# A change to a kernel

A Trainium2 kernel in raw Bass. Each change is traced through the code before it is run; then its result is given, and at the end why.

## The inputs

From the reference program:

~~~python
D_MODEL = 1024
BATCH = 1
SEQ = 512
DEPTH = 1
N_HEADS = 8
HEAD_DIM = 64
V_DIM = 2 * HEAD_DIM
QK_WIDTH = N_HEADS * 2 * HEAD_DIM
ATTN_WIDTH = N_HEADS * V_DIM
Q_BLOCK = 128
SSM_WIDTH = D_MODEL // 2
SSM_GROUP = 16
SSM_GROUPS = SSM_WIDTH // SSM_GROUP
SSM_STATE = 64
DT_MIN = 1e-3
DT_MAX = 1e-1
D_FF = 4 * D_MODEL
N_BUCKETS = 32
MAX_DISTANCE = 128
EPS = 1e-6
IN_WIDTH = 2 * QK_WIDTH + ATTN_WIDTH + SSM_WIDTH + 2 * D_MODEL
SPLITS = [QK_WIDTH, 2 * QK_WIDTH, 2 * QK_WIDTH + ATTN_WIDTH,
          2 * QK_WIDTH + ATTN_WIDTH + SSM_WIDTH,
          2 * QK_WIDTH + ATTN_WIDTH + SSM_WIDTH + D_MODEL]
kernel_name = 'hybrid_diffattn_s5_gated_block'
~~~

The reference program's inputs, by name, type and shape:

~~~text
x: float32 [1, 512, 1024]
g_mix: float32 [1, 1024]
w_in: float32 [1, 1024, 5632]
lambda_q1: float32 [1, 64]
lambda_k1: float32 [1, 64]
lambda_q2: float32 [1, 64]
lambda_k2: float32 [1, 64]
subln_g: float32 [1, 128]
rel_bias: float32 [32, 8]
ssm_a_re: float32 [1, 32, 64]
ssm_a_im: float32 [1, 32, 64]
ssm_log_dt: float32 [1, 32]
ssm_b_re: float32 [1, 32, 64, 16]
ssm_b_im: float32 [1, 32, 64, 16]
ssm_c_re: float32 [1, 32, 16, 64]
ssm_c_im: float32 [1, 32, 16, 64]
ssm_d: float32 [1, 512]
w_glu: float32 [1, 512, 2048]
w_out: float32 [1, 1024, 1024]
g_mlp: float32 [1, 1024]
w1: float32 [1, 1024, 4096]
w2: float32 [1, 4096, 1024]
g_final: float32 [1024]
~~~

## The kernel

This version passes the check below. Parts that the changes do not touch are left out, as marked.

~~~python
import math
from contextlib import ExitStack
import numpy as np
import concourse.bass as bass
from concourse import mybir
from concourse.alu_op_type import AluOpType as ALU
ACT = mybir.ActivationFunctionType
F32 = mybir.dt.float32
F32R = mybir.dt.float32r
P = 128
SEQ, D_MODEL = 512, 1024
N_HEADS, HEAD_DIM, V_DIM = 8, 64, 128
SSM_WIDTH, SSM_GROUP, SSM_GROUPS, SSM_STATE = 512, 16, 32, 64
# ... lines 14 to 18 left out
TOK = SEQ // P
KT = D_MODEL // P
UT = SSM_WIDTH // P
PAIRS = SSM_GROUPS // 2
CHUNK = 8
CHUNKS = SEQ // CHUNK
TAPS = 2 * CHUNK - 1
BIAS_W = 640
SKEW = 32
BLOCKS = N_HEADS * TOK
RING = 4
# ... lines 30 to 41 left out
def bucket_onehot():
    rel = SEQ - 1 - np.arange(BIAS_W)
# ... lines 44 to 49 left out
def build(nc, x, g_mix, w_in, lambda_q1, lambda_k1, lambda_q2, lambda_k2, subln_g, rel_bias,
# ... lines 51 to 54 left out
    at = {"next": base}
    def sb(name, shape, dt=F32, offset=None):
        size = 4 * int(np.prod(shape[1:]))
        if offset is None:
            offset = at["next"]
            at["next"] += (size + 31) // 32 * 32
        at[name] = offset
        return nc.alloc_sbuf_tensor_at(name, list(shape), dt, offset=offset)
    def sem(name):
        return ctx.enter_context(nc.semaphore(name))
    ident = sb("ident", [P, P])
    hT_hi = sb("hT_hi", [P, KT, SEQ], F32R)
    hT_lo = sb("hT_lo", [P, KT, SEQ], F32R)
    raw = sb("raw", [P, RING, 1024])
    w_hi = sb("w_hi", [P, RING, 1024], F32R)
    w_lo = sb("w_lo", [P, RING, 1024], F32R)
    mixA = sb("mixA", [P, TOK, D_MODEL])
    V = sb("V", [P, TOK, D_MODEL])
    u_sb = sb("u_sb", [P, TOK, SSM_WIDTH])
    u_nat = sb("u_nat", [P, CHUNK, PAIRS, SSM_GROUP])
    BT = sb("BT", [P, PAIRS, 2, P])
# ... lines 76 to 83 stand in the diff
    mag = sb("mag", [P, 5, PAIRS])
    powers = sb("powers", [P, CHUNK + 1, 2, PAIRS])
    pw = sb("pw", [P, 2, 2, PAIRS])
    pwt = sb("pwt", [P, 4, 4, PAIRS])
    mag8 = sb("mag8", [P, 3, PAIRS])
    eye16 = sb("eye16", [P, SSM_GROUP])
    cols = sb("cols", [P, 2 * KT + UT])
    gsub = sb("gsub", [P, V_DIM])
    ssq = sb("ssq", [P, TOK, N_HEADS])
    rsub = sb("rsub", [P, TOK, N_HEADS])
    ms = sb("ms", [P, 3, 2, TOK])
    rstd = sb("rstd", [P, 3, TOK])
    rstd2 = sb("rstd2", [P, TOK])
    mx = sb("mx", [P, 2, 2])
    nmx = sb("nmx", [P, 2, 2])
    sums = sb("sums", [P, 2, 2])
    rinv = sb("rinv", [P, 8, 2])
    cfac = sb("cfac", [P, 2, 1])
    nlam = sb("nlam", [P, 4])
    osq = sb("osq", [P, V_DIM])
# ... lines 104 to 110 stand in the diff
    c_pk = sb("c_pk", [P, 2, PAIRS, SSM_GROUP], offset=pt + 16384)
    oneh = sb("oneh", [N_BUCKETS, BIAS_W], offset=pt + 18432)
    frow = sb("frow", [N_HEADS, BIAS_W], offset=pt + 20992)
    cols_nat = sb("cols_nat", [2 * KT + UT, P], offset=pt + 23552)
    E_re = sb("E_re", [P, PAIRS, CHUNKS], offset=pt)
    E_im = sb("E_im", [P, PAIRS, CHUNKS], offset=pt + 4096)
    bbd = sb("bbd", [P, 2, PAIRS, 32], offset=pt + 8192)
    decay = sb("decay", [P, PAIRS, CHUNKS], offset=pt + 12288)
    lamv = sb("lamv", [P, 2, 2, HEAD_DIM], offset=at["BT"])
    rb = sb("rb", [N_BUCKETS, N_HEADS], offset=at["BT"] + 1024)
    dtt = sb("dtt", [PAIRS, 2, 2], offset=at["BT"] + 1088)
    BL = sb("BL", [P, PAIRS, 2, CHUNK, SSM_GROUP], offset=at["mixA"])
    bt = sb("bt", [P, 4, PAIRS, SSM_GROUP], offset=at["S"])
    Bb = sb("Bb", [P, 2, PAIRS, SSM_GROUP], offset=at["S"] + 4096)
# ... lines 125 to 130 stand in the diff
    y_rows = sb("y_rows", [P, TOK, PAIRS, 2, SSM_GROUP], offset=at["u_sb"])
    em = sb("em", [P, 2, PAIRS, CHUNKS // 2], offset=pt + 16384)
    rt = sb("rt", [P, 4, PAIRS * CHUNKS], offset=at["CL"])
    CLx = sb("CLx", [P, 2, PAIRS, CHUNK * SSM_GROUP], offset=at["u_sb"])
    Sx = sb("Sx", [P, 2, PAIRS, CHUNKS], offset=at["CL"] + 8192)
    y_sb = sb("y_sb", [P, CHUNK, PAIRS, SSM_GROUP], offset=at["CL"])
# ... lines 137 to 143 stand in the diff
    raw2 = sb("raw2", [P, RING, 1024], offset=at["u_sb"])
    T1_w = sb("T1_w", [P, 2, 1024], offset=at["UTc"])
    xg = sb("xg", [P, TOK, 512], offset=at["UTc"])
    fa_hi = sb("fa_hi", [P, 7, TILES, 256], F32R, offset=at["mixA"])
    fa_lo = sb("fa_lo", [P, 7, TILES, 256], F32R, offset=at["S"])
    fr = sb("fr", [P, 2, SEQ], offset=at["mixA"] + 28672)
    diag = sb("diag", [P, TOK, P], offset=at["mixA"] + 28672)
    ones = sb("ones", [P, P], offset=at["mixA"] + 28672 + 2048)
    fs = sb("fs", [P, 2, 2, SEQ], offset=at["CL"])
    gfin = sb("gfin", [P, D_MODEL], offset=at["CL"] + 8192)
    fsum = sb("fsum", [P, 4, 256], offset=at["CL"] + 12288)
    whole = sb("whole", [P, 2, SEQ], offset=at["CL"] + 12288)
    junk = sb("junk", [P, 512], offset=at["wT"])
    rows_rstd = sb("rows_rstd", [P, SEQ], offset=at["wT"] + 2048)
    ps = ctx.enter_context(nc.psum_tensor("ps", [P, 8, 512], F32))
    g1_col, g2_col, d_col = cols[:, 0:KT], cols[:, KT:2 * KT], cols[:, 2 * KT:2 * KT + UT]
    u_dram = nc.dram_tensor("u_dram", [SEQ, SSM_WIDTH], F32, kind="Internal").ap()
    y_dram = nc.dram_tensor("y_dram", [SEQ, SSM_WIDTH], F32, kind="Internal").ap()
    taps_dram = nc.dram_tensor("taps_dram", [SSM_WIDTH, TAPS * SSM_GROUP], F32, kind="Internal").ap()
    frow_dram = nc.dram_tensor("frow_dram", [N_HEADS, SKEW, BIAS_W], F32, kind="Internal").ap()
    x_in = [sem(f"x_in{t}") for t in range(TOK)]; cols_in = sem("cols_in"); x_again = sem("x_again")
    out_stored = sem("out_stored")
    raw2_in = [sem(f"raw2_in{i}") for i in range(RING)]
    diag_set = sem("diag_set"); rstd_spread = sem("rstd_spread"); rows_rstd_set = sem("rows_rstd_set")
    f_sum = sem("f_sum"); t1_in = sem("t1_in"); t1_sum = sem("t1_sum"); t2_sum = sem("t2_sum"); t3_sum = sem("t3_sum"); t4_sum = sem("t4_sum"); plus_done = sem("plus_done"); whole_set = sem("whole_set"); p1_joined = sem("p1_joined"); p6_joined = sem("p6_joined")
    c12_joined = sem("c12_joined"); p7_joined = sem("p7_joined"); c22_joined = sem("c22_joined"); c21_joined = sem("c21_joined")
    consts_in = sem("consts_in"); prm_in = sem("prm_in"); gfin_in = sem("gfin_in")
    frow_out = sem("frow_out"); frow_done = sem("frow_done"); frow_mm = sem("frow_mm")
    bias_in = [sem(f"bias_in{i}") for i in range(2)]
    raw_in = [sem(f"raw_in{i}") for i in range(RING)]
    w_hi_done = sem("w_hi_done"); w_lo_done = sem("w_lo_done"); unit_used = sem("unit_used")
    ident_set = sem("ident_set"); tiles_set = sem("tiles_set")
    x_squared = sem("x_squared"); x_sq = sem("x_sq"); ms_sum = sem("ms_sum")
    scale_ready = sem("scale_ready"); x_rt = sem("x_rt"); x_rstd = sem("x_rstd"); x_scaled = sem("x_scaled")
    turned = sem("turned"); hT_hi_done = sem("hT_hi_done"); hT_lo_done = sem("hT_lo_done")
    u_ready = sem("u_ready"); u_copied = sem("u_copied")
    nat_ready = sem("nat_ready"); nat_copied = sem("nat_copied"); nat_added = sem("nat_added")
    gates_done = sem("gates_done"); zt_used = sem("zt_used")
    cols_turned = sem("cols_turned"); cols_copied = sem("cols_copied")
    prep = sem("prep"); lam_dots = sem("lam_dots"); args_ready = sem("args_ready")
    prm_ready = sem("prm_ready"); prm_copied = sem("prm_copied"); prep_act = sem("prep_act")
    prm_turned = sem("prm_turned")
    bb_done = sem("bb_done"); bb_spread = sem("bb_spread"); spread_set = sem("spread_set"); c_turned = sem("c_turned"); c_packed = sem("c_packed")
    u_stored = sem("u_stored"); u_loaded = sem("u_loaded"); u_paired = sem("u_paired"); ut_turned = sem("ut_turned"); ut_copied = sem("ut_copied")
    BL_done = sem("BL_done"); bt_turned = sem("bt_turned"); bt_copied = sem("bt_copied"); CL_done = sem("CL_done")
    taps_mm = sem("taps_mm"); taps_set = sem("taps_set"); taps_stored = sem("taps_stored"); toep_in = sem("toep_in")
    drive_mm = sem("drive_mm"); drive_read = sem("drive_read"); states_done = sem("states_done")
    CL_kept = sem("CL_kept"); CL_crossed = sem("CL_crossed"); S_turned = sem("S_turned")
# ... lines 192 to 198 stand in the diff
    o_gated = sem("o_gated"); rsub_step = sem("rsub_step"); mixed_done = sem("mixed_done")
    f_relu = sem("f_relu"); f_hi_done = sem("f_hi_done")
    f_sq = sem("f_sq"); f_lo_done = sem("f_lo_done"); out_ready = sem("out_ready"); gained = sem("gained")
    rows_gained = sem("rows_gained"); last_gained = sem("last_gained"); row2_ready = sem("row2_ready"); out_ready_hi = sem("out_ready_hi")
    block = ctx.enter_context(nc.Block())
    def col_unit(w, c0):
        return w[:, c0:c0 + P].rearrange("(k p) n -> p k n", p=P)
    def row_unit(w, r0, c0):
        return w[r0:r0 + 2 * P, c0:c0 + 512].rearrange("(k p) n -> p k n", p=P)
    def unit_source(u):
        if u < U_V:
            return row_unit(w_in, 256 * u, COL_U)
        if u < U_GA:
            return row_unit(w_in, 256 * ((u - U_V) % 4), COL_V + 512 * ((u - U_V) // 4))
        if u < U_QK:
            return row_unit(w_in, 256 * ((u - U_GA) % 4), COL_GA + 512 * ((u - U_GA) // 4))
        if u < U_GS:
# ... lines 216 to 227 left out
    def down_source(c, m):
        x, y = ((0, 0), (0, 1), (1, 1), (1, 0))[m // 2]
        r0 = 1024 * c + 512 * (m % 2)
        rows = w2[r0:r0 + 512, 512 * y:512 * y + 512].rearrange("(k x p) n -> x p k n", x=2, p=P)
        return rows[x]
# ... lines 233 to 257 left out
    def product_done(eng, c, j, t):
        if t == 0:
            eng.wait_ge(nat_ready, NATS + PRODUCTS * c + turn_of(c, j) + 1)
        else:
            eng.wait_ge(unit_used, product_unit(c, j, 1) + 1)
    def last_unit(c):
        if c < 2:
            return U_V + 4 * c + 3
        if c < 4:
            return U_GA + 4 * (c - 2) + 3
        if c < 6:
            return U_GS + 4 * (c - 4) + 3
        if c < 10:
            return U_GLU + 2 * (c - 6) + 1
        return U_OUT + 4 * (c - 10) + 3
    def qk_bank(v):
# ... lines 274 to 280 stand in the diff
        return ps[:, bank, c0:c0 + P * (i + 1)]
    def paired(n):
        return n < TOK * (N_HEADS - 1)
# ... lines 284 to 290 stand in the diff
        return (6, 7, 4, 5)[n]
    def turn_y_bank(k):
        return (5, 6, 7, 4)[k]
    def turn_bank(g, k):
        if g == 2 and k >= 4:
            return k - 4
        return (B_T + k) % 8 if g == 0 else B_T + k % 4
    def wait_rows(eng, c, t):
        if t < TOK - 1:
            eng.wait_ge(nat_ready, (TOK - 1) * c + t + 1)
        else:
            eng.wait_ge(unit_used, last_unit(c) + 1)
    @block.sync
    def _(sp):
        for t in range(TOK):
            sp.dma_start(mixA[:, t, :], x[0, P * t:P * t + P, :]).then_inc(x_in[t], 16)
        def load_raw(u):
            if u >= RING:
                sp.wait_ge(w_lo_done, u - RING + 1)
            dst = raw[:, u % RING, :]
            src = unit_source(u)
            sp.dma_start(dst.rearrange("p (k n) -> p k n", k=src.shape[1]), src).then_inc(raw_in[u % RING], 16)
        def load_bias(h):
            if h >= 2:
                sp.wait_ge(score_read, 2 * TOK * (h - 1))
# ... lines 316 to 318 left out
            for p0 in range(0, P, SKEW):
                src = bass.AP(frow_dram.tensor, h * SKEW * BIAS_W + P - 1 - p0, [[BIAS_W - 1, SKEW], [1, SEQ]])
                sp.dma_start(bias[p0:p0 + SKEW, h % 2, :], src).then_inc(bias_in[h % 2], 16)
        for u in range(RING):
            load_raw(u)
        for src, dst in ((ssm_log_dt[0].rearrange("(i two) -> i two", two=2), dtt[:, 0, :]),
                         (ssm_a_re[0].rearrange("(i two) s -> i (two s)", two=2), prm[:, 0, :]),
                         (ssm_a_im[0].rearrange("(i two) s -> i (two s)", two=2), prm[:, 1, :])):
            sp.dma_start(dst, src).then_inc(prm_in, 16)
        for src, dst in ((bass.AP(subln_g.tensor, 0, [[0, P], [1, V_DIM]]), gsub[:, :]),
                         (bass.AP(lambda_q1.tensor, 0, [[0, P], [1, HEAD_DIM]]), lamv[:, 0, 0, :]),
                         (bass.AP(lambda_k1.tensor, 0, [[0, P], [1, HEAD_DIM]]), lamv[:, 0, 1, :]),
                         (bass.AP(lambda_q2.tensor, 0, [[0, P], [1, HEAD_DIM]]), lamv[:, 1, 0, :]),
                         (bass.AP(lambda_k2.tensor, 0, [[0, P], [1, HEAD_DIM]]), lamv[:, 1, 1, :]),
# ... lines 333 to 339 left out
            sp.dma_start(dst, src).then_inc(consts_in, 16)
        def load_u():
            sp.wait_ge(u_stored, 16)
            for g2 in range(2):
                src = bass.AP(u_dram.tensor, 256 * g2, [[CHUNK * SSM_WIDTH, CHUNKS], [SSM_WIDTH, CHUNK], [1, 256]])
                dst = u_nat[64 * g2:64 * g2 + 64, :, :, :].rearrange("p t i h -> p t (i h)")
                sp.dma_start(dst, src).then_inc(u_loaded, 16)
        def store_taps():
            sp.wait_ge(taps_set, 2 * UT)
            sp.dma_start(taps_dram.rearrange("(b p) n -> p b n", p=P), taps[:, :, :]).then_inc(taps_stored, 16)
        def load_toep():
# ... lines 351 to 353 left out
            for t in range(CHUNK):
                src = bass.AP(taps_dram.tensor, SSM_GROUP * (CHUNK - 1 - t),
                              [[row, SSM_GROUP], [SSM_GROUP * row, SSM_GROUPS], [1, P]])
                sp.dma_start(toep[SSM_GROUP * t:SSM_GROUP * t + SSM_GROUP, :, :], src).then_inc(toep_in, 16)
# ... lines 358 to 361 left out
        def turn_states():
            sp.wait_ge(states_done, 2)
            for g2 in range(2):
                for ri in range(2):
                    sp.dma_start(Sx[64 * ri:64 * ri + 64, g2, :, :], S[64 * g2:64 * g2 + 64, ri, :, :]).then_inc(S_turned, 16)
        def move_y():
            sp.wait_ge(y_copied, UT)
            for g2 in range(2):
                dst = bass.AP(y_dram.tensor, 256 * g2, [[CHUNK * SSM_WIDTH, CHUNKS], [SSM_WIDTH, CHUNK], [1, 256]])
                src = y_sb[64 * g2:64 * g2 + 64, :, :, :].rearrange("p t i h -> p t (i h)")
                sp.dma_start(dst, src).then_inc(y_stored, 16)
# ... lines 373 to 375 left out
        for u in range(RING, U_MLP):
# ... lines 377 to 394 left out
            if U_QK + 6 <= u < U_QK + 6 + 2 * (N_HEADS - 2) and u % 2 == 0:
                load_bias((u - U_QK - 6) // 2 + 2)
            if u == U_OUT:
                sp.wait_ge(y_mm, UT)
# ... lines 399 to 401 left out
        def load_block(m, src):
            landed = raw_in[m] if m < RING else raw2_in[m - RING]
            sp.dma_start(raw_slot(m).rearrange("p (k n) -> p k n", k=src.shape[1]), src).then_inc(landed, 16)
        for c in range(CHUNKS_FF):
            for n in range(UPS):
                if c == 0 and n < RING:
                    sp.wait_ge(w_lo_done, U_MLP + n - RING + 1)
                elif c == 0:
                    sp.wait_ge(y_turned, UT)
# ... lines 411 to 439 left out
    def _(pool):
# ... lines 441 to 448 left out
        for u in range(U_V):
            pool.wait_ge(w_hi_done, u + 1)
            nc.gpsimd.tensor_tensor(w_lo[:, u % RING, :], raw[:, u % RING, :],
                                    w_hi[:, u % RING, :].bitcast(F32), ALU.subtract).then_inc(w_lo_done, 1)
# ... lines 453 to 494 left out
    def _(act):
        def col(src):
            return src.rearrange("(k p) -> k p", p=P)
        act.wait_ge(tiles_set, 2)
        nc.scalar.activation(osq[:, 0:1], eps_t[:, :], ACT.Sqrt)
        for src, dst in ((col(g_mix[0]), cols_nat[0:KT, :]), (col(g_mlp[0]), cols_nat[KT:2 * KT, :]),
                         (col(ssm_d[0]), cols_nat[2 * KT:, :])):
            act.dma_start(dst, src).then_inc(cols_in, 16)
# ... lines 503 to 510 left out
        nc.scalar.activation(cols[:, :], ps[:, turn_bank(0, KT - 1), 0:2 * KT + UT],
# ... lines 512 to 553 left out
        def copy_c():
            for ri in range(2):
                act.wait_ge(c_turned, ri + 1)
                for g2 in range(2):
                    rows = slice(64 * g2, 64 * g2 + 64)
                    src = ps[rows, 4 + ri, :].rearrange("p (t j g h) -> p (t j) g h", t=UT, g=2, h=SSM_GROUP)
                    nc.scalar.activation(c_pk[rows, ri, :, :], src[:, :, g2, :], ACT.Identity).then_inc(c_packed, 1)
        def copy_ut():
            for n in range(UT):
# ... lines 563 to 565 left out
        def keep_cl():
            act.wait_ge(CL_done, 2)
            for g2 in range(2):
                rows = slice(64 * g2, 64 * g2 + 64)
                nc.scalar.activation(CLx[rows, g2, :, :], CL[rows, g2, :, 1:CHUNK + 1, :].rearrange("p i t h -> p i (t h)"),
                                     ACT.Identity).then_inc(CL_kept, 1)
        def copy_bt(ri):
            for n in range(UT):
                act.wait_ge(bt_turned, UT * ri + n + 1)
# ... lines 575 to 577 left out
        for u in range(U_V, U_QK):
            split_hi(u + 2)
            c, last = (u - U_V) // 4, (u - U_V) % 4 == 3
            if u == U_V + 2:
                act.wait_ge(frow_out, 2)
                act.dma_start(frow_dram, frow[:, :].unsqueeze(1).to_broadcast([N_HEADS, SKEW, BIAS_W])).then_inc(frow_done, 16)
# ... lines 584 to 592 left out
            if last:
                for t in range(TOK):
                    wait_rows(act, c, t)
                    if c < 2:
                        nc.scalar.activation(V[:, t, 512 * c:512 * c + 512], ps[:, t, :],
                                             ACT.Identity).then_inc(nat_copied, 1)
                    else:
                        if c == 2:
                            act.wait_ge(bt_turned, 2 * UT)
                        nc.scalar.activation(mixA[:, t, 512 * (c - 2):512 * (c - 1)], ps[:, t, :], ACT.Tanh,
                                             scale=0.5).then_inc(nat_copied, 1)
        def copy_qk(v):
            act.wait_ge(unit_used, U_QK + v + 1)
            h = v // 2
            if h >= 2:
                act.wait_ge(score_ready, TOK * (h - 1))
# ... lines 609 to 615 stand in the diff
            L = P * (n % TOK + 1)
            act.wait_ge(nmax_ready, n + 1)
            for m in range(2):
                nc.scalar.activation(Pm[:, n % 2, m, 0:L], Pm[:, n % 2, m, 0:L], ACT.Exp,
                                     bias=nmx[:, n % 2, m:m + 1],
                                     accum_out=sums[:, n % 2, m:m + 1]).then_inc(exp_done, 1)
        def copy_wT(n):
            L = P * (n % TOK + 1)
            beside = paired(n) and n % TOK == 0
            act.wait_ge(wT_ready, n + (2 if beside else 1))
            if n >= 2:
                act.wait_ge(pv_done, n - 1)
            c0 = P if paired(n) and n % TOK == 1 else 0
            nc.scalar.activation(wT[:, n % 2, 0:L], ps[:, turned_bank(n), c0:c0 + L], ACT.Identity).then_inc(wT_copied, 1)
        def copy_y(b):
            act.wait_ge(y_mm, b + 1)
# ... lines 632 to 650 left out
        for a in range(0, BLOCKS, 2):
            h, i = a // TOK, a % TOK
            if i == 0 and 1 <= h <= UT:
# ... lines 654 to 660 left out
            if h < N_HEADS - 1:
# ... lines 662 to 682 left out
        square_o(N_HEADS - 1)
# ... lines 684 to 686 left out
        for u in range(U_GS + 4, U_GLU):
            split_hi(u + 2)
            if u == U_GS + 4:
                for k in range(UT):
# ... lines 691 to 693 left out
                for k in range(UT):
                    act.wait_ge(gelu_done, k + 1)
                    nc.scalar.activation(gT_hi[:, k, :], yg[:, k, :], ACT.Identity).then_inc(gT_hi_done, 1)
# ... lines 697 to 732 left out
        def step_hi(g, src):
            act.wait_ge(unit_used, U_MLP + g - RING + 1)
            nc.scalar.activation(w_hi[:, g % RING, :], src, ACT.Identity).then_inc(w_hi_done, 1)
# ... lines 736 to 751 left out
        def f_hi(c, n):
            q, b = n // 2, (n // 2) % 2
            act.wait_ge(f_sq, UPS * c + n + 1)
            if n % 2 == 0:
                out, src = fa_hi[:, A11, q, :], fs[:, b, 0, 0:256]
            else:
                out, src = fa_hi[:, A12:A22 + 1, q, :], fs[:, b, 1, :].rearrange("p (a t) -> p a t", a=2)
            nc.scalar.activation(out, src, ACT.Identity).then_inc(f_hi_done, 1)
# ... lines 760 to 833 left out
    def _(dve):
        steps = [0]
        def link(ins):
            steps[0] += 1
            ins.then_inc(prep, 1)
        def settle():
            dve.wait_ge(prep, steps[0])
        TT, TS, STT = nc.vector.tensor_tensor, nc.vector.tensor_scalar, nc.vector.scalar_tensor_tensor
        def turn_lo(g, k, gain):
            dve.wait_ge(hT_hi_done, KT * g + k + 1)
            src, hi = ps[:, turn_bank(g, k), :], hT_hi[:, k, :].bitcast(F32)
            if gain is None:
                ins = TT(hT_lo[:, k, :], src, hi, ALU.subtract)
            else:
                ins = STT(out=hT_lo[:, k, :], in0=src, scalar=gain[:, k:k + 1], in1=hi,
                          op0=ALU.mult, op1=ALU.subtract)
            ins.then_inc(hT_lo_done, 1)
# ... lines 851 to 861 left out
        def split_lo(n=1):
            for _ in range(n):
# ... lines 864 to 868 left out
                TT(w_lo[:, u % RING, :], raw[:, u % RING, :], w_hi[:, u % RING, :].bitcast(F32),
                   ALU.subtract).then_inc(w_lo_done, 1)
# ... lines 871 to 896 left out
        link(STT(out=prow(RED), in0=prow(TURNS), scalar=-C1, in1=prow(TH), op0=ALU.mult, op1=ALU.add))
        settle()
        link(STT(out=prow(RED), in0=prow(TURNS), scalar=-C2, in1=prow(RED), op0=ALU.mult, op1=ALU.add))
        settle()
        link(STT(out=prow(RED), in0=prow(TURNS), scalar=-C3, in1=prow(RED), op0=ALU.mult, op1=ALU.add))
# ... lines 902 to 904 left out
        STT(out=prow(ABS), in0=prow(RED), scalar=-1.0, in1=prow(RED), op0=ALU.mult,
# ... lines 906 to 927 left out
        link(TT(prow(CI), prow(T0), prow(T1), ALU.subtract))
# ... lines 929 to 938 left out
        TS(frow[:, 0:512], ps[0:N_HEADS, 5, :], 1.0, None, ALU.mult).then_inc(frow_out, 1)
        TS(frow[:, 512:BIAS_W], ps[0:N_HEADS, 6, 0:BIAS_W - 512], 0.0, MASKED, ALU.mult, ALU.add).then_inc(frow_out, 1)
        link(TT(nlam[:, 0:1], nlam[:, 3:4], nlam[:, 2:3], ALU.subtract))
# ... lines 942 to 952 left out
        TT(Bb[:, 0, :, :], bt[:, 0, :, :], bt[:, 1, :, :], ALU.subtract).then_inc(bb_done, 1)
        TT(Bb[:, 1, :, :], bt[:, 2, :, :], bt[:, 3, :, :], ALU.add).then_inc(bb_done, 1)
        def times(out_re, out_im, a_re, a_im, b_re, b_im, n):
# ... lines 956 to 961 left out
            link(TT(out_re, t[0], t[1], ALU.subtract))
# ... lines 963 to 986 left out
        TT(BL[:, :, 0, :, :], BL[:, :, 0, :, :], bl_t[:, 0, :, :, :], ALU.subtract).then_inc(BL_done, 1)
# ... lines 988 to 993 left out
        for ri in range(2):
            for g2 in range(2):
                rows, cols = slice(64 * g2, 64 * g2 + 64), slice(16 * g2, 16 * g2 + 16)
                TS(bbd[rows, ri, :, cols], Bb[rows, ri, :, :], 1.0, None, ALU.mult).then_inc(bb_spread, 1)
        split_lo()
        dve.wait_ge(c_packed, 4)
        dve.wait_ge(ut_turned, UT)
# ... lines 1001 to 1009 left out
        link(TT(CL[:, 0, :, :, :], CL[:, 0, :, :, :], cl_t[:, :, :, :], ALU.subtract))
# ... lines 1011 to 1015 left out
        STT(out=CL[:, 1, :, :, :], in0=CL[:, 1, :, :, :], scalar=-1.0, in1=cl_t[:, :, :, :],
            op0=ALU.mult, op1=ALU.subtract).then_inc(CL_done, 2)
# ... lines 1018 to 1022 left out
        for lv in range(3):
            link(TT(pwt[:, 0, 0, :], s_re, s_re, ALU.mult))
            link(TT(pwt[:, 1, 0, :], s_im, s_im, ALU.mult))
            link(STT(out=pw[:, lv % 2, 1, :], in0=s_re, scalar=2.0, in1=s_im, op0=ALU.mult, op1=ALU.mult))
            settle()
            link(TT(pw[:, lv % 2, 0, :], pwt[:, 0, 0, :], pwt[:, 1, 0, :], ALU.subtract))
# ... lines 1029 to 1040 left out
        for lv in range(levels):
# ... lines 1042 to 1051 left out
            link(STT(out=q_im, in0=p_re, scalar=2.0, in1=p_im, op0=ALU.mult, op1=ALU.mult))
            settle()
            link(TT(E_re[:, :, n:2 * n], a, b, ALU.subtract))
            link(TT(q_re, pwt[:, 0, 0, :], pwt[:, 1, 0, :], ALU.subtract))
# ... lines 1056 to 1065 left out
        TS(taps[:, :, own:], ps[:, B_S, :].rearrange("p (b n) -> p b n", b=UT), 1.0, None, ALU.mult).then_inc(taps_set, UT)
        dve.wait_ge(taps_set, UT)
        for b in range(UT):
            at0 = taps[:, b, own:own + SSM_GROUP]
            STT(out=at0, in0=eye16[:, :], scalar=d_col[:, b:b + 1], in1=at0, op0=ALU.mult,
# ... lines 1071 to 1080 left out
        for k, (src, e) in enumerate(((in_re, er), (in_im, ei), (in_im, er), (in_re, ei))):
            TT(t[k], src, e, ALU.mult).then_inc(drive_read, 1)
# ... lines 1083 to 1085 left out
        link(TT(t[2], t[2], t[3], ALU.subtract))
# ... lines 1087 to 1091 left out
        settle()
        link(TT(t[0], t[1], er, ALU.mult))
        link(TT(t[2], t[3], ei, ALU.mult))
        dve.wait_ge(taps_stored, 16)
        link(nc.vector.memset(S[:, :, :, 0:1], 0.0))
        settle()
        link(TT(t[1], t[1], ei, ALU.mult))
        link(TT(t[3], t[3], er, ALU.mult))
        def chunks(ap):
            return ap.rearrange("p (i c) -> p i c", c=CHUNKS)[:, :, 0:CHUNKS - 1]
        TT(S[:, 0, :, 1:], chunks(t[0]), chunks(t[2]), ALU.subtract).then_inc(states_done, 1)
        settle()
        TT(S[:, 1, :, 1:], chunks(t[1]), chunks(t[3]), ALU.add).then_inc(states_done, 1)
        def gate_a(c):
            for t in range(TOK):
                dve.wait_ge(nat_copied, TOK * (2 + c) + t + 1)
# ... lines 1108 to 1117 stand in the diff
            dve.wait_ge(score_ready, scores_needed(n))
            dve.wait_ge(bias_in[h % 2], 16 * (P // SKEW) * (h // 2 + 1))
            if n >= 2:
                dve.wait_ge(wT_ready, n - 1)
            for m in range(2):
                nc.vector.tensor_tensor_reduce(
                    out=Pm[:, n % 2, m, 0:L], in0=score_place(n, m),
                    in1=bias[:, h % 2, SEQ - L:SEQ], scale=1.0, scalar=-3e38,
                    op0=ALU.add, op1=ALU.max, accum_out=mx[:, n % 2, m:m + 1]).then_inc(score_read, 1)
            dve.wait_ge(score_read, 2 * n + 2)
            TS(nmx[:, n % 2, :], mx[:, n % 2, :], -1.0, None, ALU.mult).then_inc(nmax_ready, 1)
        def post(n):
            L = P * (n % TOK + 1)
            dve.wait_ge(exp_done, 2 * n + 2)
            nc.vector.reciprocal(rinv[:, n % 8, :], sums[:, n % 2, :]).then_inc(att_step, 1)
            dve.wait_ge(att_step, 3 * n + 1)
            STT(out=cfac[:, n % 2, :], in0=rinv[:, n % 8, 1:2], scalar=sums[:, n % 2, 0:1], in1=nlam[:, 0:1],
                op0=ALU.mult, op1=ALU.mult).then_inc(att_step, 1)
            dve.wait_ge(att_step, 3 * n + 2)
            STT(out=Pm[:, n % 2, 0, 0:L], in0=Pm[:, n % 2, 1, 0:L], scalar=cfac[:, n % 2, :],
# ... lines 1138 to 1161 stand in the diff
                split_lo_to(U_GS + 4)
            if a == BLOCKS - 2:
                split_lo_to(U_GS + 6)
        gate_o(N_HEADS - 1)
        def gate_s(c):
            for t in range(TOK):
                dve.wait_ge(nat_copied, TOK * (4 + c) + t + 1)
                g = mixS[:, t, 512 * c:512 * c + 512]
                TS(g, g, 0.25, 0.25, ALU.mult, ALU.add).then_inc(gates_done, 1)
        gate_s(0)
        split_lo_to(U_GS + 7)
        for k in range(UT):
            dve.wait_ge(gT_hi_done, k + 1)
            TT(gT_lo[:, k, :], yg[:, k, :], gT_hi[:, k, :].bitcast(F32), ALU.subtract).then_inc(gT_lo_done, 1)
        split_lo_to(U_GLU + 2)
        gate_s(1)
        for half in range(2):
            cols = slice(512 * half, 512 * half + 512)
            split_lo_to(U_GLU + 4 * half + 3)
            for t in range(TOK):
                n = TOK * half + t
                dve.wait_ge(nat_copied, TOK * (6 + half) + t + 1)
                dve.wait_ge(gates_done, 4 * TOK)
                STT(out=mixS[:, t, cols], in0=zt[:, n % 2, :], scalar=1.0, in1=mixS[:, t, cols],
# ... lines 1186 to 1201 left out
            for t in range(TOK):
                dve.wait_ge(nat_added, TOK * half + t + 1)
                for h in range(4 * half, 4 * half + 4):
                    hc = slice(V_DIM * h, V_DIM * h + V_DIM)
                    STT(out=mixA[:, t, hc], in0=mixA[:, t, hc], scalar=rsub[:, t, h:h + 1], in1=mixS[:, t, hc],
# ... lines 1207 to 1226 left out
        def step_lo(g, src):
            dve.wait_ge(w_hi_done, U_MLP + g + 1)
            TT(w_lo[:, g % RING, :], src, w_hi[:, g % RING, :].bitcast(F32), ALU.subtract).then_inc(w_lo_done, 1)
# ... lines 1230 to 1234 left out
        def relu_f(c, n):
            dve.wait_ge(unit_used, up_unit(c, n) + 1)
            dve.wait_ge(f_sq, max(0, UPS * c + n - 1))
            STT(out=fr[:, n % 2, :], in0=ps[:, up_bank(c, n), :], scalar=0.0, in1=rows_rstd[:, :],
                op0=ALU.max, op1=ALU.mult).then_inc(f_relu, 1)
        def f_lo(c, n):
            q, b = n // 2, (n // 2) % 2
            if n % 2 == 0:
                op, src = slice(A11, A11 + 1), fs[:, b, 0:1, 0:256]
            else:
                op, src = slice(A12, A22 + 1), fs[:, b, 1, :].rearrange("p (a t) -> p a t", a=2)
            dve.wait_ge(f_hi_done, 3 * (TILES * c + q) + n % 2 + 1)
            TT(fa_lo[:, op, q, :], src, fa_hi[:, op, q, :].bitcast(F32), ALU.subtract).then_inc(f_lo_done, 1)
        def sums_f(c, q):
# ... lines 1249 to 1253 left out
            TT(s1, a22, a21, ALU.subtract).then_inc(f_sum, 1)
            TT(s3, a11, a21, ALU.subtract).then_inc(f_sum, 1)
            dve.wait_ge(f_sum, done + 1)
            STT(out=s2, in0=s1, scalar=-1.0, in1=a11, op0=ALU.mult, op1=ALU.subtract).then_inc(f_sum, 1)
            dve.wait_ge(f_sum, done + 3)
            TT(s4, a12, s2, ALU.add).then_inc(f_sum, 1)
        def sums_lo(c, q):
            dve.wait_ge(f_hi_done, 3 * (TILES * c + q) + 3)
            TT(fa_lo[:, S1:S4 + 1, q, :], fsum[:, :, :], fa_hi[:, S1:S4 + 1, q, :].bitcast(F32),
               ALU.subtract).then_inc(f_lo_done, 1)
        def plus(c, j, t, row, side, before):
# ... lines 1265 to 1267 left out
            TT(x2[:, row, cols], x2[:, row, cols], ps[:, product_bank(c, j, t), :],
               ALU.subtract if j == 3 else ALU.add).then_inc(plus_done, 1)
# ... lines 1270 to 1291 left out
        def join_p6():
# ... lines 1293 to 1296 left out
            for t in range(2):
                dve.wait_ge(p6_joined, t + 1)
                dve.wait_ge(plus_done, PLUS * (LAST_FF - 1) + 7 + t)
                TT(x2[:, t, 512:1024], x2[:, t, 512:1024], whole[:, t, :], ALU.subtract).then_inc(c12_joined, 1)
        def join_p7():
# ... lines 1302 to 1305 left out
            for t in range(2):
                dve.wait_ge(p7_joined, t + 1)
                dve.wait_ge(plus_done, PLUS * (LAST_FF - 1) + 4 + 2 * t)
                TT(x2[:, 2 + t, 512:1024], x2[:, 2 + t, 512:1024], whole[:, t, :], ALU.subtract).then_inc(c22_joined, 1)
# ... lines 1310 to 1313 left out
        def finish_row(t):
            row_rstd(t)
            cols = half_cols(t, 1)
            STT(out=x2[:, t, cols], in0=x2[:, t, cols], scalar=rstd[:, 2, t:t + 1], in1=gfin[:, cols],
# ... lines 1318 to 1404 left out
    def _(pe):
        def mm3(dst, a_hi, a_lo, b_hi, b_lo, start, stop):
            nc.tensor.matmul(dst, a_hi, b_hi, start=start, stop=False)
            nc.tensor.matmul(dst, a_hi, b_lo, start=False, stop=False)
            return nc.tensor.matmul(dst, a_lo, b_hi, start=False, stop=stop)
# ... lines 1410 to 1415 left out
        def row_unit_mm(u, c, r, n_rows, hi, lo, ready, per_row, tiles=range(TOK)):
# ... lines 1417 to 1423 left out
                    if t == 0 and ready is not None:
                        pe.wait_ge(ready, per_row + k + 1)
                    wc = slice(512 * k2, 512 * k2 + 512)
                    tc_ = slice(P * t, P * t + P)
                    mm = mm3(ps[:, t, :], hi[:, k, tc_], lo[:, k, tc_], w_hi[:, u % RING, wc],
                             w_lo[:, u % RING, wc], r == 0 and k2 == 0, r == n_rows - 1 and k2 == 1)
                if r == n_rows - 1 and t < TOK - 1:
                    mm.then_inc(nat_ready, 1)
            if TOK - 1 in tiles:
                unit_done(mm)
        def unit_done(mm):
            mm.then_inc(unit_used, 1)
        COPIED = {0: 0, 1: 1, 2: 2, 3: 3, 4: 4, 5: 5, 6: 6, 8: 7}
        ADDED = {7: 0, 9: 1, 10: 2, 11: 3}
        def nat_free(c, t):
            if c == 0:
# ... lines 1440 to 1446 stand in the diff
                else:
                    pe.wait_ge(nat_copied, TOK * c + t - 1)
            elif c == 5:
                if t < B_WT:
                    pe.wait_ge(score_read, 2 * BLOCKS)
                elif t == B_WT:
                    pe.wait_ge(wT_copied, BLOCKS)
                else:
                    pe.wait_ge(o_gated, BLOCKS)
            elif c - 1 in COPIED:
                pe.wait_ge(nat_copied, TOK * COPIED[c - 1] + t + 1)
            else:
                pe.wait_ge(nat_added, TOK * ADDED[c - 1] + t + 1)
        def turn(g, ks, src, ready, count):
            pe.wait_ge(ready, count)
            for k in ks:
                if k >= 4:
                    pe.wait_ge(hT_lo_done, KT * g + k - 3)
                elif g == 1:
                    pe.wait_ge(qk_copied, 2 * N_HEADS)
                    pe.wait_ge(nat_copied, 5 * TOK)
                    pe.wait_ge(gelu_done, UT)
                elif g == 2:
                    pe.wait_ge(hT_lo_done, 2 * KT)
                for t in range(TOK):
                    mm = nc.tensor.transpose(ps[:, turn_bank(g, k), P * t:P * t + P], src[:, t, P * k:P * k + P],
# ... lines 1473 to 1478 left out
        for t in range(TOK):
# ... lines 1480 to 1484 left out
            if t == 0:
                pe.wait_ge(cols_in, 16 * N_COLS)
                nc.tensor.transpose(ps[:, turn_bank(0, KT - 1), 0:2 * KT + UT], cols_nat[:, :],
                                    ident[0:2 * KT + UT, 0:2 * KT + UT]).then_inc(cols_turned, 1)
# ... lines 1489 to 1492 left out
        for u in range(U_SSM, U_V):
            pe.wait_ge(w_lo_done, u + 1)
            for t in range(TOK):
# ... lines 1496 to 1505 left out
                elif u == U_V - 1:
# ... lines 1507 to 1514 left out
        def bias_row():
            pe.wait_ge(consts_in, 16 * N_CONST)
            pe.wait_ge(u_copied, 3)
            nc.tensor.matmul(ps[0:N_HEADS, 5, :], rb[:, :], oneh[:, 0:512], start=True, stop=True)
            nc.tensor.matmul(ps[0:N_HEADS, 6, 0:BIAS_W - 512], rb[:, :], oneh[:, 512:BIAS_W], start=True,
                             stop=True).then_inc(frow_mm, 1)
        def turn_c():
            for ri in range(2):
# ... lines 1523 to 1526 left out
                for ut in range(UT):
# ... lines 1528 to 1530 left out
        def turn_u():
            pe.wait_ge(u_paired, 1)
            for n in range(UT):
                if n == 0:
                    pe.wait_ge(frow_out, 2)
                elif n == 1:
# ... lines 1537 to 1543 left out
        def turn_bl(ri):
            pe.wait_ge(BL_done, ri + 1)
            for n in range(UT):
                if ri:
                    pe.wait_ge(bt_copied, n + 1)
                else:
                    pe.wait_ge(ut_copied, UT)
# ... lines 1551 to 1554 left out
        def kernel_taps():
            pe.wait_ge(bb_spread, 4)
            pe.wait_ge(CL_done, 2)
            pe.wait_ge(bt_copied, UT + 1)
# ... lines 1559 to 1565 left out
        def drive():
            pe.wait_ge(bt_copied, 2 * UT)
# ... lines 1568 to 1576 left out
        def readouts(b):
            if b == 0:
                pe.wait_ge(S_turned, 64)
# ... lines 1580 to 1582 left out
            pe.wait_ge(score_read, 2 * TOK * (b + 1))
# ... lines 1584 to 1593 left out
        def turn_y():
            pe.wait_ge(y_ordered, TOK)
            pe.wait_ge(y_copied, UT)
            for k in range(UT):
                if turn_y_bank(k) in (B_QK, B_GATE):
                    pe.wait_ge(nat_copied, 5 * TOK)
                else:
                    pe.wait_ge(score_read, 2 * BLOCKS)
                for t in range(TOK):
                    rows = y_rows[:, t, 4 * k:4 * k + 4, :, :].rearrange("p i g h -> p (i g h)")
                    mm = nc.tensor.transpose(ps[:, turn_y_bank(k), P * t:P * t + P], rows, ident[:, :])
# ... lines 1605 to 1610 left out
            if u == U_V + 1:
                turn_c()
            if u == U_V + 3:
                turn_u()
            if u == U_BT:
                turn_bl(0)
            if u == U_BT + 1:
                turn_bl(1)
            if u == U_TAPS:
                kernel_taps()
            if u == U_DRIVE:
                drive()
        def qk_part(v, ks):
            u = U_QK + v
            if ks[0] == 0:
                pe.wait_ge(w_lo_done, u + 1)
# ... lines 1627 to 1636 stand in the diff
                    pe.wait_ge(drive_read, 4)
            mm = col_mm(u, qk_bank(v), ks)
            if ks[-1] == KT - 1:
                unit_done(mm)
# ... lines 1641 to 1669 stand in the diff
            for j in range(i + 1):
                mm = nc.tensor.transpose(ps[:, turned_bank(n), c0 + P * j:c0 + P * j + P], Pm[:, n % 2, 0, P * j:P * j + P],
                                         ident[:, :])
            mm.then_inc(wT_ready, 1)
        def pv(n):
            h, i = n // TOK, n % TOK
            pe.wait_ge(wT_copied, n + 1)
            if i == 0 and h:
                pe.wait_ge(o_gated, TOK * h)
            for j in range(i + 1):
                mm = nc.tensor.matmul(ps[:, B_O, P * i:P * i + P], wT[:, n % 2, P * j:P * j + P],
                                      V[:, j, V_DIM * h:V_DIM * h + V_DIM], start=(j == 0), stop=(j == i))
            mm.then_inc(pv_done, 1)
        def gate_tile(t):
            nat_free(4, t)
            for r in range(4):
# ... lines 1686 to 1696 left out
        for h in range(N_HEADS - 1):
# ... lines 1698 to 1712 left out
            if h < UT:
                readouts(h)
        for n in range(TOK * (N_HEADS - 1), BLOCKS):
            if n % TOK == 0:
                scores(N_HEADS - 1)
# ... lines 1718 to 1729 left out
        for u in range(U_GLU, U_OUT):
            n = u - U_GLU
            row_unit_mm(u, 6 + n // 2, n % 2, 2, gT_hi, gT_lo, gT_lo_done, 0)
# ... lines 1733 to 1749 left out
        def up(c, n):
# ... lines 1751 to 1754 left out
            elif c == 0:
                pe.wait_ge(f_relu, (0, 0, 0, 0, 1, 2, 5, 6)[n])
            elif n < 2:
# ... lines 1758 to 1769 left out
        def product(c, j):
# ... lines 1771 to 1773 left out
            for t in range(2):
                bank, rows = product_bank(c, j, t), slice(P * t, P * t + P)
                if c == 0 and j in (0, 2, 4):
                    if j == 0:
                        pe.wait_ge(f_relu, 3 + t)
                    elif j == 2:
# ... lines 1780 to 1784 left out
                elif j == 3:
                    pe.wait_ge(plus_done, PLUS * c + 1 + t)
                elif j == 5 and c < LAST_FF:
                    pe.wait_ge(plus_done, PLUS * c + 4 + 2 * t)
                elif j == 5:
                    pe.wait_ge(p1_joined, t + 1)
                    pe.wait_ge(whole_set, t + 1)
                elif j == 6 and c < LAST_FF:
                    pe.wait_ge(plus_done, PLUS * c + 7 + t)
                elif j == 6:
                    pe.wait_ge(p6_joined, t + 1)
                for i in range(2):
# ... lines 1797 to 1799 left out
                    for k2 in range(2):
# ... lines 1801 to 1805 left out
                        mm = mm3(ps[:, bank, :], fa_hi[:, op, q, rows], fa_lo[:, op, q, rows],
# ... lines 1807 to 1822 left out
def kernel(**inputs):
# ... lines 1824 to 1833 left out
    out = nc.dram_tensor("out", (1, SEQ, D_MODEL), F32, kind="ExternalOutput").ap()
# ... lines 1835 to 1837 left out
~~~

## The check

Each version is built for the chip and then run in the instruction-level simulator with its race detector on. The run must end, and the outputs must be finite and agree with the reference within bounds. A version can fail by a data race, a semaphore race, a deadlock, NaN or inf, wrong values, a read of memory that it has not written, or a refusal by the build. The simulator fills memory that was never written with NaN and refuses most reads of bytes that still belong to an earlier tile.

## Change 1, to the kernel above

~~~diff
--- before.py
+++ after.py
@@ -76,8 +76,8 @@
     UTc = sb("UTc", [P, PAIRS, P])
     CL = sb("CL", [P, 2, PAIRS, CHUNK + 1, SSM_GROUP])
     S = sb("S", [P, 2, PAIRS, CHUNKS])
-    qT = sb("qT", [P, 2, SEQ])
-    kT = sb("kT", [P, 2, SEQ])
+    q_hi = sb("q_hi", [P, 2, SEQ], F32R)
+    k_hi = sb("k_hi", [P, 2, SEQ], F32R)
     bias = sb("bias", [P, 2, SEQ])
     Pm = sb("Pm", [P, 2, 2, SEQ])
     wT = sb("wT", [P, 2, SEQ])
@@ -104,7 +104,7 @@
     eps_t = sb("eps_t", [P, 1])
     halfpi = sb("halfpi", [P, 1])
     assert at["next"] <= nc.sbuf_usable_end, (at["next"], nc.sbuf_usable_end)
-    pt = at["qT"]
+    pt = at["q_hi"]
     prm = sb("prm", [PAIRS, 20, P], offset=pt)
     b_nat = sb("b_nat", [P, 2, PAIRS, SSM_GROUP], offset=pt + 10240)
     c_nat = sb("c_nat", [P, 2, UT, 2, SSM_STATE], offset=pt + 12288)
@@ -125,6 +125,8 @@
     turned_powers = sb("turned_powers", [P, CHUNK, 2, PAIRS], offset=at["S"] + 6144)
     bl_t = sb("bl_t", [P, 2, PAIRS, CHUNK, SSM_GROUP], offset=at["CL"])
     cl_t = sb("cl_t", [P, PAIRS, CHUNK + 1, SSM_GROUP], offset=at["u_sb"])
+    q_lo = sb("q_lo", [P, 2, SEQ], F32R, offset=at["S"])
+    k_lo = sb("k_lo", [P, 2, SEQ], F32R, offset=at["S"] + 4096)
     taps = sb("taps", [P, UT, TAPS * SSM_GROUP], offset=at["S"])
     toep = sb("toep", [P, SSM_GROUPS, P], offset=at["BT"])
     u_pairs = sb("u_pairs", [P, PAIRS, CHUNK, SSM_GROUP], offset=at["u_sb"])
@@ -137,7 +139,7 @@
     y_nat = sb("y_nat", [P, TOK, SSM_WIDTH], offset=at["u_nat"])
     yg = sb("yg", [P, UT, SEQ], offset=at["CL"])
     mixS = sb("mixS", [P, TOK, D_MODEL], offset=at["V"])
-    gT_hi = sb("gT_hi", [P, UT, SEQ], F32R, offset=at["qT"])
+    gT_hi = sb("gT_hi", [P, UT, SEQ], F32R, offset=at["q_hi"])
     gT_lo = sb("gT_lo", [P, UT, SEQ], F32R, offset=at["bias"])
     zt = sb("zt", [P, 2, SEQ], offset=at["Pm"] + 4096)
     x2 = sb("x2", [P, TOK, D_MODEL], offset=at["BT"])
@@ -192,7 +194,7 @@
     y_mm = sem("y_mm"); y_copied = sem("y_copied"); y_stored = sem("y_stored"); y_loaded = sem("y_loaded"); y_ordered = sem("y_ordered")
     y_turned = sem("y_turned"); gelu_done = sem("gelu_done")
     gT_hi_done = sem("gT_hi_done"); gT_lo_done = sem("gT_lo_done")
-    qk_copied = sem("qk_copied")
+    qk_copied = sem("qk_copied"); qk_lo_done = sem("qk_lo_done")
     score_ready = sem("score_ready"); first_map = sem("first_map"); score_read = sem("score_read"); nmax_ready = sem("nmax_ready")
     exp_done = sem("exp_done"); att_step = sem("att_step"); wT_ready = sem("wT_ready")
     wT_copied = sem("wT_copied"); pv_done = sem("pv_done"); o_squared = sem("o_squared")
@@ -274,7 +276,11 @@
         if v == 1:
             return B_SCORE
         return (B_QK, B_GATE)[v % 2]
-    SCORE_ORDER = ((1, 0), (2, 1), (2, 0), (1, 1), (0, 0), (0, 1), (3, 0), (3, 1))
+    HI_HI, LO_HI, HI_LO = range(3)
+    SCORE_ORDER = ((2, 0, 0), (2, 1, 0), (2, 0, 1), (2, 1, 1), (2, 0, 2), (2, 1, 2),
+                   (1, 0, 0), (0, 1, 0), (0, 1, 1), (1, 0, 1), (0, 1, 2), (1, 0, 2),
+                   (3, 1, 0), (0, 0, 0), (0, 0, 1), (3, 1, 1), (0, 0, 2), (3, 0, 0), (3, 1, 2),
+                   (3, 0, 1), (1, 1, 0), (1, 1, 1), (3, 0, 2), (1, 1, 2))
     def score_place(n, m):
         i = n % TOK
         bank, c0 = ((B_SCORE + m, 0), (5, 256 * m), (B_SCORE + m, P), (6 + m, 0))[i]
@@ -284,7 +290,7 @@
     def turned_bank(n):
         return B_QK if paired(n) and n % TOK == TOK - 1 else B_WT
     def scores_needed(n):
-        return TOK * (n // TOK) + (3, 1, 3, 4)[n % TOK]
+        return TOK * (n // TOK) + (1, 4, 4, 4)[n % TOK]
     def gate_bank(c, t):
         return (B_QK, B_GATE)[t % 2] if c == 4 else t
     def ut_bank(n):
@@ -609,7 +615,7 @@
             if v == 0:
                 act.wait_ge(states_done, 2)
                 act.wait_ge(frow_done, 16)
-            dst = (qT, kT)[v % 2][:, h % 2, :]
+            dst = (q_hi, k_hi)[v % 2][:, h % 2, :]
             nc.scalar.activation(dst, ps[:, qk_bank(v), :], ACT.Identity,
                                  scale=(HEAD_DIM ** -0.5 if v % 2 == 0 else 1.0)).then_inc(qk_copied, 1)
         def exps(n):
@@ -1108,10 +1114,22 @@
                 g = mixA[:, t, 512 * c:512 * c + 512].rearrange("p (h v) -> p h v", v=V_DIM)
                 STT(out=g, in0=g, scalar=1.0, in1=gsub[:, :].unsqueeze(1).to_broadcast([P, 4, V_DIM]),
                     op0=ALU.add, op1=ALU.mult).then_inc(gates_done, 1)
+        def lo_qk(v):
+            dve.wait_ge(qk_copied, v + 1)
+            if v == 0:
+                dve.wait_ge(S_turned, 64)
+            h, src = v // 2, ps[:, qk_bank(v), :]
+            if v % 2 == 0:
+                ins = STT(out=q_lo[:, h % 2, :], in0=src, scalar=HEAD_DIM ** -0.5, in1=q_hi[:, h % 2, :].bitcast(F32),
+                          op0=ALU.mult, op1=ALU.subtract)
+            else:
+                ins = TT(k_lo[:, h % 2, :], src, k_hi[:, h % 2, :].bitcast(F32), ALU.subtract)
+            ins.then_inc(qk_lo_done, 1)
         split_lo_to(U_QK + 2)
         gate_a(0)
         split_lo_to(U_QK + 3)
-        gate_a(1)
+        lo_qk(0)
+        lo_qk(1)
         def pre(n):
             h, i = n // TOK, n % TOK
             L = P * (i + 1)
@@ -1138,24 +1156,29 @@
                 in1=Pm[:, n % 2, 0, 0:L], op0=ALU.mult, op1=ALU.add).then_inc(att_step, 1)
         def gate_o(h):
             dve.wait_ge(o_squared, TOK * (h + 1))
+            dve.wait_ge(gates_done, TOK if h < N_HEADS // 2 else 2 * TOK)
             for i in range(TOK):
                 n = TOK * h + i
                 g = mixA[:, i, V_DIM * h:V_DIM * h + V_DIM]
                 STT(out=g, in0=ps[:, B_O, P * i:P * i + P], scalar=rinv[:, n % 8, 0:1], in1=g,
                     op0=ALU.mult, op1=ALU.mult).then_inc(o_gated, 1)
-        dve.wait_ge(gates_done, 2 * TOK)
         for a in range(0, BLOCKS, 2):
             h, i = a // TOK, a % TOK
             pre(a)
             pre(a + 1)
             post(a)
+            if i and h < N_HEADS - 1:
+                lo_qk(2 * h + 2)
             post(a + 1)
+            if i and h < N_HEADS - 1:
+                lo_qk(2 * h + 3)
             if i == 0 and h >= 1:
                 gate_o(h - 1)
             if a == 0:
                 split_lo_to(U_QK + 4)
             elif a == 2:
                 split_lo_to(U_QK + 6)
+                gate_a(1)
             elif h < N_HEADS - 1 and i == 0:
                 split_lo_to(U_QK + 2 * (h + 1) + 4)
             if a == BLOCKS - 6:
@@ -1440,7 +1463,7 @@
                 pe.wait_ge(hT_lo_done, KT)
             elif c == 4:
                 if t == 0:
-                    pe.wait_ge(qk_copied, 2 * N_HEADS)
+                    pe.wait_ge(qk_lo_done, 2 * N_HEADS)
                     pe.wait_ge(wT_copied, TOK * (N_HEADS - 1))
                 elif t == 1:
                     pe.wait_ge(score_read, 2 * (BLOCKS - 2))
@@ -1627,10 +1650,10 @@
                 if v == 1:
                     pe.wait_ge(nat_copied, 3 * TOK + 1)
                 elif v % 2:
-                    pe.wait_ge(qk_copied, v - 1)
+                    pe.wait_ge(qk_lo_done, v - 1)
                     pe.wait_ge(score_read, 2 * TOK * (v // 2 - 1) + 4)
                 elif v:
-                    pe.wait_ge(qk_copied, v - 1)
+                    pe.wait_ge(qk_lo_done, v - 1)
                     if v >= 4:
                         pe.wait_ge(wT_copied, TOK * (v // 2 - 1))
                 else:
@@ -1641,29 +1664,35 @@
         for v in range(2):
             qk_part(v, range(KT))
         def scores(h):
-            pe.wait_ge(qk_copied, 2 * h + 2)
             if h == 0:
                 pe.wait_ge(nat_copied, 4 * TOK)
+                pe.wait_ge(qk_lo_done, 2)
             else:
+                pe.wait_ge(qk_copied, 2 * h + 2)
                 pe.wait_ge(score_read, 2 * TOK * h)
-            for i, m in SCORE_ORDER:
-                L = P * (i + 1)
-                if (i, m) == (1, 1):
+            for i, m, part in SCORE_ORDER:
+                if (i, m, part) == (2, 0, LO_HI):
+                    pe.wait_ge(qk_lo_done, 2 * h + 1)
+                if (i, m, part) == (2, 0, HI_LO):
+                    pe.wait_ge(qk_lo_done, 2 * h + 2)
+                if (i, m, part) == (1, 1, HI_HI):
                     pe.wait_ge(first_map, h + 1)
-                if (i, m) == (TOK - 1, 0) and 1 <= h <= UT:
+                if (i, m, part) == (TOK - 1, 1, HI_HI) and 1 <= h <= UT:
                     pe.wait_ge(y_copied, h)
                 rows = slice(HEAD_DIM * m, HEAD_DIM * m + HEAD_DIM)
-                mm = nc.tensor.matmul(score_place(TOK * h + i, m), qT[rows, h % 2, P * i:P * i + P],
-                                      kT[rows, h % 2, 0:L], start=True, stop=True)
-                if (i, m) == (1, 0):
+                q, k = (q_lo if part == LO_HI else q_hi), (k_lo if part == HI_LO else k_hi)
+                mm = nc.tensor.matmul(score_place(TOK * h + i, m), q[rows, h % 2, P * i:P * i + P],
+                                      k[rows, h % 2, 0:P * (i + 1)], start=(part == HI_HI), stop=(part == HI_LO))
+                if (i, m, part) == (1, 0, HI_LO):
                     mm.then_inc(first_map, 1)
-                elif m == 1 and i != 2:
-                    mm.then_inc(score_ready, 2 if i == 0 else 1)
+                if (i, m, part) == (0, 0, HI_LO):
+                    mm.then_inc(score_ready, 1)
+            mm.then_inc(score_ready, 3)
         def turn_w(n):
             pe.wait_ge(att_step, 3 * n + 3)
             i = n % TOK
             if paired(n) and i == TOK - 1:
-                pe.wait_ge(qk_copied, 2 * (n // TOK) + 3)
+                pe.wait_ge(qk_lo_done, 2 * (n // TOK) + 3)
             elif n and not (paired(n) and i == 1):
                 pe.wait_ge(wT_copied, n)
             c0 = P if paired(n) and i == 1 else 0
~~~

### Trace

1. The hunks, in order.
- `qT`, `kT` become `q_hi`, `k_hi` (F32R, same size); `pt` and `gT_hi` follow the new name.
- New `q_lo` at `at["S"]` and `k_lo` at `at["S"] + 4096`, each [P, 2, 512].
- New semaphore `qk_lo_done`.
- `SCORE_ORDER` becomes 24 triples (i, m, part); `scores_needed` becomes (1, 4, 4, 4).
- `copy_qk` writes `q_hi`/`k_hi`.
- New `lo_qk(v)` on VectorE: reads `ps[:, qk_bank(v), :]`, writes `q_lo`/`k_lo`. `gate_a(1)` moves to a == 2. The `gates_done` wait moves into `gate_o`.
- `nat_free`, `qk_part`, `turn_w`: `qk_copied` waits become `qk_lo_done`.
- `scores(h)`: three accumulating matmuls per place, new waits and increments.

2. Space. `S` is 2·16·64·4 = 8192 bytes; `q_lo` and `k_lo` are 2·512·4 = 4096 each and fill it exactly. The allocation total is unchanged.

3. Earlier owners of the `S` bytes. `turn_states` reads `S` in four DMAs, each +16 on `S_turned`; `lo_qk(0)` holds `dve.wait_ge(S_turned, 64)`, the full count. The store of `taps` was awaited by `dve.wait_ge(taps_stored, 16)` before the memset of `S`. `turn_states` needs only `states_done` 2, which VectorE raises earlier; its place in the SP queue is left out. The later owner `fa_lo` is written after `f_hi_done`, far past the last score.

4. Operands. ScalarE writes an F32R destination as in `step_hi`; VectorE writes an F32R lo from one PSUM input and one bitcast SBUF input as in `turn_lo`. The score matmuls take F32R on both sides with 64 partitions starting at 0 or 64, both operands on the same `rows`, at most 512 columns. No printed rule is broken; any builder check on F32R row tiles is not printed.

5. Are lo tiles written before they are read? h = 0: `pe.wait_ge(qk_lo_done, 2)` covers both. h = 3: the first LO_HI entry is (2,0,1), which waits `qk_lo_done` 7 (`lo_qk(6)`); the first HI_LO entry (2,0,2) waits 8. The hi tiles are covered by `qk_copied` 8. Overwrite of slot h % 2: `lo_qk(2h+2)` waits `qk_copied` 2h+3, and that copy waits `score_ready` ≥ TOK·h, the completion of head h−1, the slot's last reader.

6. The map of `score_place`: (0,m) is bank B_SCORE+m, columns 0:128; (2,m) is bank B_SCORE+m, columns 128:512; (1,m) is bank 5, columns 256m:256m+256; (3,m) is bank 6+m. All write 128 partitions.

7. Does a `start=True` clear the bits of an open group? The Trainium skill, PSUM — Partial Sum Buffer, states that a first matmul clears the bits of its whole bank on the quadrants written. Positions in the order:
- B_SCORE: (2,0) at 1, 3, 5; (0,0) at 14, 15, 17.
- B_SCORE+1: (2,1) at 2, 4, 6; (0,1) at 8, 9, 11.
- Bank 5: (1,0) at 7, 10, 12; (1,1) at 21, 22, 24.
- Bank 6: (3,0) at 18, 20, 23. Bank 7: (3,1) at 13, 16, 19.
Each group closes before the next start in its bank, and all 8 places have parts 0, 1, 2 in order. Data of the closed group is kept. B_SCORE's value is left out; the layout requires it apart from 5, 6, 7.

8. Row tiles. m = 0 and m = 1 are different row tiles, and only bank 5 takes both. (1,0,2) increments `first_map`, and (1,1,0) waits `first_map` ≥ h+1. That edge orders the pair.

9. `score_ready`. Per head: +1 at position 17, +3 at position 24, total 4 = TOK, so `copy_qk`'s `TOK * (h - 1)` still matches. `pre` for i = 0 waits 4h+1 and reads B_SCORE and B_SCORE+1. The Trainium skill, TensorE: Matmul & The Clock Gate, states that matmuls start and end in program order, so position 17 covers (0,1,2) at 11. Positions 18 to 24 write banks 5, 6, 7 only, so VectorE's read meets no TensorE write in its banks. i = 1, 2, 3 wait 4h+4, reached only by the last matmul. Values step 4h → 4h+1 → 4h+4 from one engine, and both awaited values are hit exactly.

10. Readers of the qk banks before TensorE overwrites them. `qk_part(v)` waits `qk_lo_done` v−1, that is `lo_qk(v-2)`, the same bank for v = 2, 4, 5 and on. `lo_qk` waits `qk_copied` v+1, so ScalarE's read is also done, and the two engines never read the bank together. Bank B_SCORE holds k of v = 1: `scores(0)` waits `qk_lo_done` 2 before writing it. `turn_w` for i = 3 writes B_QK after `qk_lo_done` 2h+3, i.e. `lo_qk(2h+2)`, the reader of that bank. For h = 6 that is 15, `lo_qk(14)`.

11. B_GATE as a score bank. `qk_part` for odd v waits `score_read` 8(v//2 − 1)+4, the reads of block i = 1, and `turn_u` and `turn_y_bank` use of 5 point to B_GATE = 5; the constant is left out. Then `scores(h)` writes bank 5 at position 7, after the wait on `qk_lo_done` 2h+2 at position 5, which is `lo_qk(2h+1)`, the VectorE read of that bank. The order holds either way.

12. `y_copied` wait. It now stands at (3,1,0), position 13, the first write to bank 6 or 7; (3,0,0) follows at 18. Both are covered. `turn` with g = 1 keeps `qk_copied` 16, but earlier on TensorE `scores(7)` waits `qk_lo_done` 16 at (2,0,2) and `nat_free(4, 0)` does too.

13. Deadlock? VectorE at a = 2: `pre(2)`, `pre(3)`, `post(2)`, `lo_qk(2)`, `post(3)`, `lo_qk(3)`. `lo_qk(2)` needs `copy_qk(2)`, which needs unit U_QK+2; `split_lo_to(U_QK + 3)` stands before it, and `qk_part(2)` needs `qk_lo_done` 1. `lo_qk(3)` needs unit U_QK+3, split at a == 0 by `split_lo_to(U_QK + 4)`, and `score_read` 4. For h = 1, units U_QK+4 and +5 come from `split_lo_to(U_QK + 6)` at a == 2. A cycle would need TensorE to place `qk_part(2h+2)` after `turn_w(4h+3)`, but that `turn_w` already waited `qk_copied` 2h+3, which requires the part earlier. A cycle would also need `qk_part(2h+3)` behind `scores(h+1)`, which waits its copy. ScalarE placing `copy_qk(2h+2)` behind `copy_wT(4h+3)` is excluded the same way; `exps(4h+2)`, `exps(4h+3)` need only `pre`. The loop bodies on ScalarE and TensorE are left out, so the exact interleave is not confirmed. Counts end at `lo_qk(15)` at h = 6, total 16.

14. Gates. `gate_a(0)` gives `gates_done` 4, and covers heads 0 to 3 (columns 0:512); `gate_a(1)` at a == 2 brings 8 before `gate_o(0)` at a == 4, so neither wait can block. `gate_a(1)` waits `nat_copied` up to 16, long reached. The first printed reader of those columns after `gate_a` is `gate_o`, which holds the wait.

15. Values. Dropping lo·lo matches the `mm3` scheme. `q_lo` = src·0.125 − `q_hi`, with the same exact power-of-two scale as the copy.

16. Weighing. No printed line gives a fault. The riskiest new accesses are VectorE's early read of B_SCORE banks while the head's matmuls continue, closed by the increment at (0,0,HI_LO) with only banks 5 to 7 after it, and `q_lo`/`k_lo` over `S`, closed by `dve.wait_ge(S_turned, 64)`. The residual risks are a cycle or race through omitted loop bodies, then a builder refusal of the F32R row-tile matmuls. The version is expected to pass.

Verdict before the run: it passes the check (chance of passing: 66 in 100).

### Result

The version passed the check. It also gave the right result on a Trainium2 chip.

## Why change 1 passed

A near version failed with a data race:

~~~text
PsumBankConflict: PSUM bank conflict (core 0): PE WRITE(ps) and the earlier PE WRITE(ps) both use PSUM bank 5, partitions 0-31, and nothing orders them: the earlier instruction is PE instruction #738 and engine PE is only synchronized with PE instructions through #720. PSUM collision: two Tensor Engine matmuls from different row tiles (stationary operands at SBUF partitions 0 and 64, tiling mode 64x128) write the same PSUM bank quadrant (partitions 0-127 and 0-127) without ordering. The PE array runs different row tiles of one tiling mode concurrently; on trn2 this is NRT error 1004 (PSUM_COLLISION) at 4 or more fp32 columns per matmul and silently wrong sums at 1-2 columns.
[cut]
~~~

From that version to this one:

~~~diff
--- before.py
+++ after.py
@@ -196,5 +196,5 @@
     gT_hi_done = sem("gT_hi_done"); gT_lo_done = sem("gT_lo_done")
     qk_copied = sem("qk_copied"); qk_lo_done = sem("qk_lo_done")
-    score_ready = sem("score_ready"); score_read = sem("score_read"); nmax_ready = sem("nmax_ready")
+    score_ready = sem("score_ready"); first_map = sem("first_map"); score_read = sem("score_read"); nmax_ready = sem("nmax_ready")
     exp_done = sem("exp_done"); att_step = sem("att_step"); wT_ready = sem("wT_ready")
     wT_copied = sem("wT_copied"); pv_done = sem("pv_done"); o_squared = sem("o_squared")
@@ -1676,4 +1676,6 @@
                 if (i, m, part) == (2, 0, HI_LO):
                     pe.wait_ge(qk_lo_done, 2 * h + 2)
+                if (i, m, part) == (1, 1, HI_HI):
+                    pe.wait_ge(first_map, h + 1)
                 if (i, m, part) == (TOK - 1, 1, HI_HI) and 1 <= h <= UT:
                     pe.wait_ge(y_copied, h)
@@ -1682,4 +1684,6 @@
                 mm = nc.tensor.matmul(score_place(TOK * h + i, m), q[rows, h % 2, P * i:P * i + P],
                                       k[rows, h % 2, 0:P * (i + 1)], start=(part == HI_HI), stop=(part == HI_LO))
+                if (i, m, part) == (1, 0, HI_LO):
+                    mm.then_inc(first_map, 1)
                 if (i, m, part) == (0, 0, HI_LO):
                     mm.then_inc(score_ready, 1)
~~~

The place most open to a fault is PSUM bank 5. `score_place` gives `(5, 256 * m)` for i = 1, so both maps write it. `rows = slice(HEAD_DIM * m, HEAD_DIM * m + HEAD_DIM)` starts their operands at partitions 0 and 64, two row tiles. The deciding rule is in the message and in the Trainium skill, PSUM — Partial Sum Buffer: different row tiles of one tiling mode must not write one bank quadrant at the same time, even at disjoint columns, and software has to order them.

Two lines do that: `mm.then_inc(first_map, 1)` on (1, 0, HI_LO), the last m = 0 write to bank 5 (position 12 of 24), and `pe.wait_ge(first_map, h + 1)` before (1, 1, HI_HI), position 21. The change moved this existing pair to the last and first parts.

The near version lacks exactly these lines. Its message names bank 5 and stationary operands at partitions 0 and 64. The pair is likely a (1, 0) matmul, #738, and (1, 1, HI_HI); the printed message gives instruction numbers, not (i, m, part). TensorE was synchronized with itself only through #720, and queue position did not count as order. Both sources give error 1004 at 4 or more columns; these matmuls write 256. The near version on a chip: not run. This version gave the right result there.

The trace in hindsight. Step 8 decided it: it found bank 5 taking both row tiles and closed it with the `first_map` increment and wait, the lines the near version lacks. Step 16 ranked two other accesses as riskiest and left this pair out. Step 5 misnames a slot: `lo_qk(2h+2)` writes slot (h + 1) % 2, not h % 2. That is the slot head h−1 read, so its conclusion holds. Step 11 calls `lo_qk(2h+1)` the read of B_GATE, which holds only for h ≥ 1; `lo_qk(1)` reads B_SCORE. The other steps hold, recounted.

Steps resting on left-out lines: 3 (place of `turn_states` in the SP queue), 7 (value of B_SCORE), 11 (B_GATE = 5 inferred), 12 (the bank that `copy_y` reads), 13 (loop bodies on ScalarE and TensorE), 14 (printed readers only). The result settles the doubts of steps 4, 13 and 16: the build accepted the F32R row-tile matmuls, the run ended, and the detector reported no race.

To carry over. When score matmuls are split into accumulating parts or reordered, list for each PSUM bank the start partitions of the operands that write it. Where two row tiles of one tiling mode share a bank quadrant, check that a semaphore wait or an explicit drain orders the last matmul of one before the first of the other.
